# A change to a kernel

A Trainium2 kernel in raw Bass. Each change is traced through the code before it is run; then its result is given, and at the end why.

## The inputs

From the reference program:

~~~python
D_MODEL = 1024
BATCH = 1
SEQ = 256
DEPTH = 2
CHUNK = 64
MEM_LEN = 256
D_MIX = D_MODEL
D_POOL = D_MIX // 4
D_SCONV = (D_MIX - D_POOL) // 2
D_CONF = D_MIX - D_POOL - D_SCONV
POOL_WINDOWS = (2, 4, 8, 16)
N_POOL_GROUPS = len(POOL_WINDOWS)
POOL_GROUP = D_POOL // N_POOL_GROUPS
SCONV_WIDTH = 3
CONF_WIDTH = 31
SPLITS = (D_POOL, D_POOL + D_SCONV, D_POOL + 2 * D_SCONV, D_POOL + 3 * D_SCONV,
          D_POOL + 3 * D_SCONV + D_CONF)
D_IN = D_POOL + 3 * D_SCONV + 2 * D_CONF
N_MEM_HEADS = 4
MEM_HEAD_DIM = D_MODEL // N_MEM_HEADS
D_FF = 2816
N_EXPERTS = 8
TOP_K = 2
D_FF_EXPERT = 3584
N_DENSE = (DEPTH + 1) // 2
N_MOE = DEPTH // 2
EPS = 1e-6
kernel_name = "hybrid_pool_sconv_conformer_moe_trunk"
_drawn_inputs = setup_inputs
def setup_inputs(seed: int = 0) -> dict:
    key = jax.random.key(seed)
    ks = jax.random.split(key, 32)
    def nrm(k, shape, scale):
        return jax.random.normal(k, shape, dtype=jnp.float32) * scale
    def gain(k, shape):
        return 1.0 + 0.1 * jax.random.normal(k, shape, dtype=jnp.float32)
    L = DEPTH
    return {
        'x': nrm(ks[0], (BATCH, SEQ, D_MODEL), 1.0),
        'mem': nrm(ks[1], (BATCH, MEM_LEN, D_MODEL), 1.0),
        'mix_norm_g': gain(ks[2], (L, D_MODEL)),
        'w_in': nrm(ks[3], (L, D_MODEL, D_IN), D_MODEL ** -0.5),
        'pool_w': nrm(ks[4], (L, N_POOL_GROUPS, POOL_GROUP, POOL_GROUP), POOL_GROUP ** -0.5),
        'pool_scale': gain(ks[5], (L, D_POOL)),
        'sconv_w': nrm(ks[6], (L, SCONV_WIDTH, D_SCONV), SCONV_WIDTH ** -0.5),
        'conf_w': nrm(ks[7], (L, CONF_WIDTH, D_CONF), CONF_WIDTH ** -0.5),
        'conf_b': nrm(ks[8], (L, D_CONF), 0.02),
        'conf_ln_g': gain(ks[9], (L, D_CONF)),
        'conf_ln_b': nrm(ks[10], (L, D_CONF), 0.02),
        'group_norm_g': gain(ks[11], (L, D_MIX)),
        'w_out': nrm(ks[12], (L, D_MIX, D_MODEL), D_MIX ** -0.5),
        'mem_norm_g': gain(ks[13], (D_MODEL,)),
        'w_mem_kv': nrm(ks[14], (D_MODEL, 2 * D_MODEL), D_MODEL ** -0.5),
        'xattn_norm_g': gain(ks[15], (L, D_MODEL)),
        'w_q': nrm(ks[16], (L, D_MODEL, D_MODEL), D_MODEL ** -0.5),
        'w_o': nrm(ks[17], (L, D_MODEL, D_MODEL), D_MODEL ** -0.5),
        'ffn_norm_g': gain(ks[18], (L, D_MODEL)),
        'w_gu_dense': nrm(ks[19], (N_DENSE, D_MODEL, 2 * D_FF), D_MODEL ** -0.5),
        'w_down_dense': nrm(ks[20], (N_DENSE, D_FF, D_MODEL), D_FF ** -0.5),
        'w_router': nrm(ks[21], (N_MOE, D_MODEL, N_EXPERTS), D_MODEL ** -0.5),
        'w_gu_moe': nrm(ks[22], (N_MOE, N_EXPERTS, D_MODEL, 2 * D_FF_EXPERT), D_MODEL ** -0.5),
        'w_down_moe': nrm(ks[23], (N_MOE, N_EXPERTS, D_FF_EXPERT, D_MODEL), D_FF_EXPERT ** -0.5),
        'final_norm_g': gain(ks[24], (D_MODEL,)),
    }
def setup_inputs(seed=0):
    import zlib
    import numpy as np
    out = dict(_drawn_inputs(seed))
    spreads = {}
    factors = {'xattn_norm_g': 2.779}
    for name, (base, spread) in spreads.items():
        noise = np.random.default_rng([zlib.crc32(name.encode()), seed]).standard_normal(out[name].shape)
        drawn = base * np.exp(spread * noise) if base else spread * noise
        out[name] = __import__('jax').numpy.asarray(drawn.astype(out[name].dtype))
    for name, factor in factors.items():
        out[name] = (out[name] * factor).astype(out[name].dtype)
    return out
~~~

## The kernel

This version passes the check below. Parts that the changes do not touch are left out, as marked.

~~~python
from contextlib import ExitStack
import concourse.bass as bass
from concourse import mybir
ALU = mybir.AluOpType
ACT = mybir.ActivationFunctionType
AX = mybir.AxisListType
F32 = mybir.dt.float32
F32R = mybir.dt.float32r
I32 = mybir.dt.int32
U32 = mybir.dt.uint32
P = 128
D = 1024
S = 256
NT = S // P
KD = D // P
EPS = 1e-6
NPOOL, NSC, NCONF = 2, 3, 3
NZ = NPOOL + 3 * NSC + 2 * NCONF
TAPS, SCTAPS = 31, 3
# ... lines 20 to 23 left out
E = 8
FE = 3584
CE = FE // 512
SLOTS = 128
PIECE = 2048
RAW = 7
SPLIT = 3
AHEAD = SPLIT - 1
AHEAD_E = SPLIT
C_ID, C_ONE, C_TRI, C_IOTA, C_INV = 0, 128, 256, 384, 512
C_IOTA8 = C_INV + 2 * S
C_MEAN = C_IOTA8 + 8
C_ALL = C_MEAN + 128
ROWS = {}
_at = 0
for _name, _n in (("pool_scale", 2 * NPOOL), ("sconv_w", 2 * SCTAPS * NSC), ("conf_b", 2 * NCONF),
                  ("conf_ln_g", 2 * NCONF), ("conf_ln_b", 2 * NCONF), ("group_norm_g", 2 * KD)):
    ROWS[_name] = _at
# ... lines 42 to 48 stand in the diff
    out = {}
    for m in range(layer + 1):
        for name, pieces, chunks in (("win", N_WIN, len(WIN_CHUNKS)), ("kv", N_KV * (m == 0), 4 * (m == 0)),
                                     ("wout", N_SQ, 4), ("wq", N_SQ, 2), ("wo", N_SQ, 2),
                                     ("ffn", N_FFN * (m == 0), 0)):
            if m == layer:
                out[name] = (q, n)
            q += pieces
            n += chunks
    out["end"] = (q, n)
    return out
# ... lines 60 to 73 stand in the diff
    return (0 if j == 0 else 3 * j - 1) + (kind == "up")
def trunk(nc, x, mem, mix_norm_g, w_in, pool_w, pool_scale, sconv_w, conf_w, conf_b, conf_ln_g,
          conf_ln_b, group_norm_g, w_out, mem_norm_g, w_mem_kv, xattn_norm_g, w_q, w_o, ffn_norm_g,
          w_gu_dense, w_down_dense, w_router, w_gu_moe, w_down_moe, final_norm_g, table, out):
    with ExitStack() as ctx:
        def sb(name, shape, dt=F32, scope=ctx):
            return scope.enter_context(nc.sbuf_tensor(name, shape, dt))
# ... lines 81 to 85 left out
        res = sb("res", [P, NT, D])
# ... lines 87 to 90 left out
        cst = sb("cst", [P, C_ALL])
        rows = sb("rows", [P, 3, P])
        par = sb("par", [P, NROW + 2 * NCW])
# ... lines 94 to 98 left out
        ident, ones = cst[:, C_ID:C_ID + P], cst[:, C_ONE:C_ONE + P]
# ... lines 100 to 107 left out
        hpad = sb("hpad", [P, NCONF, TAPS - 1 + S], scope=dense)
        upad = sb("upad", [P, NPOOL, 16 + S], scope=dense)
        win2 = sb("win2", [P, NPOOL, 16 + S], scope=dense)
        win4 = sb("win4", [P, NPOOL, 16 + S], scope=dense)
# ... lines 112 to 131 left out
        prod = [sb(f"prod{i}", [P, 512], scope=moe) for i in range(2)]
# ... lines 133 to 159 left out
        bank = [ctx.enter_context(nc.psum_tensor(f"bank{i}", [P, 512], F32)) for i in range(8)]
        pair = ((bank[0], bank[1]), (bank[2], bank[3]))
        scr = xn[:, :, :].rearrange("p t d -> p (t d)").rearrange("p (b s) -> p b s", s=S)
        z_sq = scr
# ... lines 164 to 169 stand in the diff
        used = sem("used")
        pair_free = [sem(f"pair_free{i}") for i in range(2)]
        s_x = [sem(f"x_in{t}") for t in range(NT)]
        s_mem, s_cst, s_rows, s_wr, s_pw = (sem(n) for n in ("mem_in", "cst_in", "rows_in", "wr_in", "poolw_in"))
        conf_silu = sem("conf_silu")
        ffn_half = sem("ffn_first_half")
        group_a, out_half = sem("out_pool_sconv"), sem("out_first_half")
        diags, conv_pe, conv_act = sem("diags"), sem("conv_pe"), sem("conv_act")
# ... lines 178 to 180 left out
        pads = sem("pads_zeroed")
        bd_zero = sem("pool_bd_zeroed")
        par_t = sem("par_transposed")
        par_c = sem("par_copied")
        norm_ss, norm_sd, norm_x = sem("norm_ss"), sem("norm_sd"), sem("norm_x")
        norm_t, norm_hi, norm_lo = sem("norm_t"), sem("norm_hi"), sem("norm_lo")
        mix_dve, mix_act, mix_pe, mix_pool = sem("mix_dve"), sem("mix_act"), sem("mix_pe"), sem("mix_pool")
# ... lines 188 to 191 left out
        chain = sem("dve_chain")
# ... lines 193 to 206 left out
        def kn(w, rows0, nk, c0, n):
            return w[rows0:rows0 + nk * P, c0:c0 + n].rearrange("(k p) n -> p k n", p=P)
        def dense_stream():
            for layer in range(2):
                for b0, nb in WIN_CHUNKS[:-1]:
                    for half in range(2):
                        yield kn(w_in[layer], half * 512, 4, b0 * P, 512)
                yield kn(w_in[layer], 0, KD, 0, P)
                if layer == 0:
                    for c in range(4):
                        for half in range(2):
                            yield kn(w_mem_kv, half * 512, 4, c * 512, 512)
                for i in range(4):
                    yield kn(w_out[layer], i * 256, 2, 0, D)
                for w in (w_q[layer], w_o[layer]):
# ... lines 222 to 249 left out
        def load(sp, q, src, raw_free):
# ... lines 251 to 253 left out
            dst = raw[q % RAW][:, 0:nk * n].rearrange("p (k n) -> p k n", k=nk)
# ... lines 255 to 304 left out
        def _(pool):
# ... lines 306 to 313 left out
            for name, src in (("pool_scale", pool_scale), ("conf_b", conf_b), ("conf_ln_g", conf_ln_g),
                              ("conf_ln_b", conf_ln_b), ("group_norm_g", group_norm_g)):
                src = src.rearrange("l (b p) -> (l b) p", p=P)
                pool.dma_start(rows[ROWS[name]:ROWS[name] + src.shape[0], 0, :], src).then_inc(s_rows, 16)
            src = sconv_w.rearrange("l k (b p) -> (l k b) p", p=P)
            pool.dma_start(rows[ROWS["sconv_w"]:ROWS["sconv_w"] + src.shape[0], 0, :], src).then_inc(s_rows, 16)
            for layer in range(2):
                src = conf_w[layer].rearrange("k (b p) -> (k b) p", p=P)
                pool.dma_start(rows[0:NCW, 1 + layer, :], src).then_inc(s_rows, 16)
# ... lines 323 to 327 left out
            nc.gpsimd.memset(win16[:, :], 0.0).then_inc(pads, 1)
# ... lines 329 to 336 left out
            pool.wait_ge(pads, 1)
            steps = [0]
            def link(ins):
                steps[0] += 1
                ins.then_inc(pchain, 1)
                pool.wait_ge(pchain, steps[0])
            pool.wait_ge(s_cst, 16)
            for layer in range(2):
# ... lines 345 to 352 stand in the diff
                link(nc.gpsimd.tensor_tensor(win8[:, H:], win4[:, 1, H:], win4[:, 1, H - 4:H - 4 + S], ALU.add))
                link(nc.gpsimd.tensor_tensor(win16[:, H:], win8[:, H:], win8[:, H - 8:H - 8 + S], ALU.add))
                inv = cst[:, C_INV:C_INV + 2 * S].rearrange("p (b s) -> p b s", b=2)
                h = P // 2
                for b, lo_w, hi_w in ((0, win2[0:h, 0, H:], win4[h:P, 0, H:]), (1, win8[0:h, H:], win16[h:P, H:])):
                    nc.gpsimd.tensor_tensor(z[0:h, b, :], lo_w, inv[0:h, b, :], ALU.mult)
                    link(nc.gpsimd.tensor_tensor(z[h:P, b, :], hi_w, inv[h:P, b, :], ALU.mult))
                nc.gpsimd.tensor_tensor(z[:, 0:NPOOL, :], z[:, 0:NPOOL, :], upad[:, :, H:],
                                        ALU.subtract).then_inc(mix_pool, 1)
# ... lines 362 to 369 left out
        def _(act):
            act.dma_start(cst[:, :], table).then_inc(s_cst, 16)
            act.dma_start(gain[:, :], mix_norm_g[0:1, :].broadcast_to([P, D])).then_inc(s_gain0, 16)
            unread = iter(range(40, 64))
            def preload(function):
                c = next(unread)
                nc.scalar.activation(small[:, c:c + 1], eps_col, function)
            qn = [0]
            def hi_upto(q):
                while qn[0] <= q:
                    split_hi(act, qn[0], SIZES[qn[0]] if qn[0] < MOE0 else PIECE)
                    qn[0] += 1
            def norm(n, src=res, landed=None, last_adds=None):
                preload(ACT.Sqrt)
                for c in range(2):
                    if last_adds is not None:
                        act.wait_ge(added, last_adds + (c + 1))
                    elif landed is None:
                        act.wait_ge(res_added, 2 * (n - 2) + c + 1)
                    elif c == 0:
                        act.wait_ge(landed, 16)
                    cols = slice(c * 512, (c + 1) * 512)
                    nc.scalar.activation(xn[:, 0, cols], src[:, 0, cols], ACT.Square,
                                         accum_out=part[:, 0, c:c + 1]).then_inc(squared, 1)
                act.wait_ge(norm_ss, n + 1)
                nc.scalar.activation(sd, ss, ACT.Sqrt, scale=1.0 / D, bias=eps_col).then_inc(norm_sd, 1)
            def norm_split(n):
                for g in range(2):
                    for t in range(NT):
                        act.wait_ge(norm_t, 4 * n + 2 * g + t + 1)
                        nc.scalar.activation(act_hi[:, 4 * g:4 * g + 4, t * P:(t + 1) * P],
                                             bank[4 + 2 * g + t][:, :].rearrange("p (k s) -> p k s", k=4),
                                             ACT.Copy).then_inc(norm_hi, 1)
# ... lines 403 to 405 left out
            for layer in range(2):
                q0, n0 = BASE[layer]["win"]
                norm_i = 0 if layer == 0 else 4
                if layer:
                    norm(4)
# ... lines 411 to 455 stand in the diff
                def pe_(name):
                    act.wait_ge(mix_pe, step(MIX_PE, name, layer))
                def sconv_squares():
                    d("sconv_y")
                    nc.scalar.activation(z_sq[:, 2:5, :], z[:, 2:5, :], ACT.Square).then_inc(mix_act, 1)
                def sconv_root():
                    pe_("sconv_ssq")
                    nc.scalar.activation(stat[:, 4, :], bank[4][:, 0:S], ACT.Sqrt, scale=1.0 / 384,
                                         bias=eps_col).then_inc(mix_act, 1)
                def pool_squares():
                    d("pool_y")
                    nc.scalar.activation(z_sq[:, 0:2, :], z[:, 0:2, :], ACT.Square).then_inc(mix_act, 1)
                def group_hi(name, b0, b1):
                    d("y_" + name)
                    nc.scalar.activation(act_hi[:, b0:b1, :], z[:, b0:b1, :], ACT.Copy).then_inc(mix_act, 1)
                def pool_root():
# ... lines 472 to 477 stand in the diff
                    for c in range(4):
                        n = n0 + c
                        hi_upto(q0 + 2 * c + 1 + AHEAD)
                        if c == 2:
                            sconv_root()
                            pool_squares()
                        act.wait_ge(used, q0 + 2 * c + 2)
# ... lines 485 to 491 left out
                        else:
                            for t in range(NT):
                                ins = nc.scalar.activation(v[:, t, (c - 2) * 512:(c - 1) * 512], pair[n % 2][t][:, :],
                                                           ACT.Copy)
                        ins.then_inc(pair_free[n % 2], 1)
                        if c == 0:
                            sconv_squares()
                            preload(ACT.Sqrt)
# ... lines 500 to 515 stand in the diff
                                         bias=par[:, cb:cb + 1]).then_inc(conv_act, 1)
                hi_upto(q0 + 3)
                preload(ACT.Sqrt)
                d("centred")
                nc.scalar.activation(z_sq[:, 5:8, :], conf, ACT.Square).then_inc(mix_act, 1)
                pe_("var")
                nc.scalar.activation(stat[:, 1, :], bank[5][:, 0:S], ACT.Sqrt, scale=1.0 / 384,
                                     bias=eps_col).then_inc(mix_act, 1)
                preload(ACT.Silu)
                def conf_hi(b):
                    gg = ROWS["group_norm_g"] + layer * KD + 5 + b
                    act.wait_ge(conf_silu, layer * NCONF + b + 1)
                    nc.scalar.activation(act_hi[:, 5 + b, :], z[:, 11 + b, :], ACT.Copy,
                                         scale=par[:, gg:gg + 1]).then_inc(mix_act, 1)
# ... lines 530 to 539 left out
                nc.scalar.activation(z_sq[:, 5:8, :], conf, ACT.Square).then_inc(mix_act, 1)
# ... lines 541 to 548 left out
                q0, n0 = BASE[layer]["wq"]
# ... lines 550 to 648 left out
        def _(dve):
            steps = [0]
            def done(ins):
                steps[0] += 1
                ins.then_inc(chain, 1)
                return steps[0]
# ... lines 655 to 666 left out
            def norm(n, src=res, landed=None):
                if landed is not None:
                    dve.wait_ge(landed, 16)
                    for c in range(2):
                        last = square(src, c)
                    dve.wait_ge(chain, last)
                dve.wait_ge(squared, 2 * n + 2)
                nc.vector.tensor_tensor(ss, part[:, :, 0], part[:, :, 1], ALU.add).then_inc(norm_ss, 1)
                dve.wait_ge(norm_sd, n + 1)
                link(nc.vector.reciprocal(rstd, sd))
                if n == 0:
                    dve.wait_ge(s_gain0, 16)
                else:
                    dve.wait_ge(s_gain, 16 * n)
                order = [(t, c) for c in range(2) for t in range(NT)]
                for t, c in (sorted(order) if n == 7 else order):
                    cols = slice(c * 512, (c + 1) * 512)
                    nc.vector.scalar_tensor_tensor(out=xn[:, t, cols], in0=src[:, t, cols], scalar=rstd[:, t:t + 1],
                                                   in1=gain[:, cols], op0=ALU.mult,
                                                   op1=ALU.mult).then_inc(norm_x, 1)
            def norm_split(n):
                for g in range(2):
                    for t in range(NT):
                        i = 2 * g + t
                        dve.wait_ge(norm_hi, 4 * n + i + 1)
                        dst = act_lo[:, 4 * g:4 * g + 4, t * P:(t + 1) * P]
# ... lines 693 to 697 left out
            def add_half(c, banks):
                cols = slice(c * 512, (c + 1) * 512)
                nc.vector.tensor_tensor(res[:, 0, cols], banks[0][:, :], res[:, 0, cols], ALU.add).then_inc(res_added, 1)
                return nc.vector.tensor_tensor(res[:, 1, cols], banks[1][:, :], res[:, 1, cols], ALU.add)
            def add_chunks(q0, n0):
                for c in range(2):
# ... lines 704 to 708 left out
                    last = square(res, c)
                dve.wait_ge(chain, last)
# ... lines 711 to 715 left out
            for layer in range(2):
                conf = z[:, 11:14, :]
                q0, n0 = BASE[layer]["win"]
                norm_i = 0
                if layer:
                    norm_i = 4
# ... lines 722 to 727 left out
                if layer == 0:
                    dve.wait_ge(par_t, 1)
                    nc.vector.tensor_copy(par[:, 0:NROW], bank[4][:, 0:NROW])
                    nc.vector.tensor_copy(par[:, NROW:NROW + NCW], bank[4][:, P:P + NCW])
                    nc.vector.tensor_copy(par[:, NROW + NCW:], bank[4][:, 2 * P:2 * P + NCW]).then_inc(par_c, 1)
                chunk_out(n0)
                chunk_out(n0 + 1)
                dve.wait_ge(pads, 1)
                dve.wait_ge(par_c, 1)
# ... lines 737 to 762 stand in the diff
                    for _ in range(n):
                        next(taps, None)
                def pieces_with_taps(first, last, n):
                    for q in range(first, last + 1):
                        lo_upto(q + AHEAD)
                        some_taps(n)
# ... lines 769 to 775 stand in the diff
                    for k in range(SCTAPS):
                        for b in range(NSC):
                            acc = z[:, 2 + b, :]
                            col = ROWS["sconv_w"] + (layer * SCTAPS + k) * NSC + b
# ... lines 780 to 782 left out
                            else:
                                dve.wait_ge(chain, sc_at[b])
# ... lines 785 to 787 left out
                    dve.wait_ge(chain, sc_at[-1])
                    nc.vector.tensor_tensor(z[:, 2:5, :], z[:, 2:5, :], z[:, 5:8, :], ALU.mult).then_inc(mix_dve, 1)
                def pool_y():
                    dve.wait_ge(mix_pe, step(MIX_PE, "pool", layer))
                    for b in range(NPOOL):
                        c = ROWS["pool_scale"] + layer * NPOOL + b
                        ins = nc.vector.tensor_scalar(z[:, b, :], bank[6][:, b * S:(b + 1) * S], par[:, c:c + 1],
                                                      None, ALU.mult)
                    ins.then_inc(mix_dve, 1)
                def normalised(sd_name, row, blocks):
                    a(sd_name)
                    link(nc.vector.reciprocal(stat[:, row, :], stat[:, row, :]))
                    for k in blocks:
                        c = ROWS["group_norm_g"] + layer * KD + k
                        ins = nc.vector.scalar_tensor_tensor(out=z[:, k, :], in0=z[:, k, :], scalar=par[:, c:c + 1],
                                                             in1=stat[:, row, :], op0=ALU.mult, op1=ALU.mult)
                    ins.then_inc(mix_dve, 1)
                if layer == 0:
# ... lines 806 to 810 left out
                    pieces_with_taps(q1, q1 + 3, 6)
                    pool_y()
                    pieces_with_taps(q1 + 4, q1 + 5, 6)
                    normalised("sconv_sd", 4, (2, 3, 4))
# ... lines 815 to 828 stand in the diff
                    nc.vector.tensor_tensor(act_lo[:, b0:b1, :], z[:, b0:b1, :],
# ... lines 830 to 851 stand in the diff
                    nc.vector.scalar_tensor_tensor(out=act_lo[:, 5 + b, :], in0=z[:, 11 + b, :], scalar=par[:, c:c + 1],
                                                   in1=act_hi[:, 5 + b, :].bitcast(F32), op0=ALU.mult,
                                                   op1=ALU.subtract).then_inc(mix_dve, 1)
                lo_upto(q0 + N_SQ - 1 + AHEAD)
                a("rms_sd")
                link(nc.vector.reciprocal(group_rstd, group_sd))
                for c in range(2):
# ... lines 859 to 861 left out
                    else:
                        dve.wait_ge(used, q0 + N_SQ)
                    cols = slice(c * 512, (c + 1) * 512)
                    for t in range(NT):
                        nc.vector.scalar_tensor_tensor(out=res[:, t, cols], in0=pair[n % 2][t][:, :],
                                                       scalar=group_rstd[:, t:t + 1], in1=res[:, t, cols], op0=ALU.mult,
                                                       op1=ALU.add).then_inc(pair_free[n % 2] if t else res_added, 1)
                    dve.wait_ge(pair_free[n % 2], n // 2 + 1)
                    last = square(res, c)
                dve.wait_ge(chain, last)
# ... lines 872 to 1001 left out
                    def product(c):
                        dve.wait_ge(used, before + (MOE0 + (0 if c == 0 else 6 * c - 2) + 4))
                        dve.wait_ge(m_sil, it * CE + (c + 1))
                        nc.vector.tensor_tensor(prod[c % 2][:, :], pair[c % 2][1][:, :], sil[c % 2][:, :],
                                                ALU.mult).then_inc(m_prod, 1)
# ... lines 1007 to 1064 left out
        def _(pe):
            mm = nc.tensor.matmul
            def norm_transpose(n):
                for g in range(2):
                    for t in range(NT):
                        pe.wait_ge(norm_x, 4 * n + 2 * g + t + 1)
                        for k in range(4):
                            kk = 4 * g + k
                            ins = nc.tensor.transpose(bank[4 + 2 * g + t][:, k * P:(k + 1) * P],
                                                      xn[:, t, kk * P:(kk + 1) * P], ident)
                        ins.then_inc(norm_t, 1)
# ... lines 1076 to 1079 left out
            def columns(q, banks, k0, nk, nb, first, last):
                hi, lo = take(q, nk)
                for b in range(nb):
                    dst = banks[b // 2][:, (b % 2) * S:(b % 2) * S + S]
                    cols = slice(b * P, (b + 1) * P)
                    for k in range(nk):
                        begin = first and k == 0 and b % 2 == 0
                        end = last and k == nk - 1
                        mm(dst, hi[:, k, cols], act_hi[:, k0 + k, :], start=begin, stop=False, skip_group_check=True)
                        mm(dst, hi[:, k, cols], act_lo[:, k0 + k, :], start=False, stop=False, skip_group_check=True)
                        ins = mm(dst, lo[:, k, cols], act_hi[:, k0 + k, :], start=False, stop=end,
                                 skip_group_check=True)
                ins.then_inc(used, 1)
            def tokens(q, banks, k0, first, last):
# ... lines 1094 to 1100 left out
                ins.then_inc(used, 1)
            def free_pair(n):
                if n >= 2:
                    pe.wait_ge(pair_free[n % 2], n // 2)
            def product(q0, n0, chunks, how, norm_i=None):
                for c in range(chunks):
                    n = n0 + c
                    free_pair(n)
                    for half in range(2):
                        q = q0 + 2 * c + half
                        if norm_i is not None and c == 0:
                            pe.wait_ge(norm_lo, 4 * norm_i + 2 * half + 2)
                        if how == "columns":
                            columns(q, pair[n % 2], 4 * half, 4, 4, half == 0, half == 1)
                        else:
                            tokens(q, pair[n % 2], 4 * half, half == 0, half == 1)
            pe.wait_ge(s_cst, 16)
            norm_transpose(0)
            for layer in range(2):
# ... lines 1120 to 1140 stand in the diff
                    ins.then_inc(mix_pe, 1)
                def pool_product():
                    pe.wait_ge(mix_pool, layer + 1)
                    pe.wait_ge(s_pw, 16 * 8)
                    for b in range(NPOOL):
                        ins = mm(bank[6][:, b * S:(b + 1) * S], pool_bd[:, layer * NPOOL + b, :], z[:, b, :],
                                 start=True, stop=True)
                    ins.then_inc(mix_pe, 1)
                def sconv_sum():
                    pe.wait_ge(mix_act, step(MIX_ACT, "sconv_sq", layer))
                    col_sum(bank[4][:, 0:S], z_sq, (2, 3, 4))
# ... lines 1152 to 1157 stand in the diff
                    pool_product()
                    product(q1 + 2, n1 + 1, 1, "columns")
                    sconv_sum()
                    product(q1 + 4, n1 + 2, 1, "tokens")
# ... lines 1162 to 1176 stand in the diff
                    for c in range(2):
                        if first:
                            free_pair(n + c)
                        w = slice(c * 512, (c + 1) * 512)
                        for t in range(NT):
                            dst = pair[(n + c) % 2][t][:, :]
# ... lines 1183 to 1187 left out
                        if k == 4:
                            ins.then_inc(group_a, 1)
                        elif c == 0 and k == KD - 1:
                            ins.then_inc(out_half, 1)
# ... lines 1192 to 1206 stand in the diff
                for t in range(NT):
                    for b in (5, 6, 7):
                        ins = mm(bank[4][:, t:t + 1], z_sq[:, b, t * P:(t + 1) * P], ones[:, 0:1], start=b == 5,
                                 stop=b == 7)
                ins.then_inc(mix_pe, 1)
                pe.wait_ge(mix_dve, step(MIX_DVE, "lo_conf2", layer))
                out_rows(q0 + 3, 0, (6, 7), n0 + 2, last=True).then_inc(used, 1)
                norm_i += 2 if layer == 0 else 1
                norm_transpose(norm_i)
                q0, n0 = BASE[layer]["wq"]
                product(q0, n0, 2, "columns", norm_i)
                for n in (n0, n0 + 1):
                    pe.wait_ge(pair_free[n % 2], n // 2 + 1)
# ... lines 1220 to 1245 left out
                if layer == 0:
                    q0, n0 = BASE[0]["ffn"]
                    def down(j):
                        hi, lo = take(q0 + ffn_piece("down", j), 2)
                        pe.wait_ge(f_alo, j + 1)
                        for c in range(2):
                            w = slice(c * 512, (c + 1) * 512)
                            for t in range(NT):
                                dst = bank[4 + 2 * t + c][:, :]
# ... lines 1255 to 1417 left out
~~~

## The check

Each version is built for the chip and then run in the instruction-level simulator with its race detector on. The run must end, and the outputs must be finite and agree with the reference within bounds. A version can fail by a data race, a semaphore race, a deadlock, NaN or inf, wrong values, a read of memory that it has not written, or a refusal by the build. The simulator fills memory that was never written with NaN and refuses most reads of bytes that still belong to an earlier tile.

## Change 1, to the kernel above

~~~diff
--- before.py
+++ after.py
@@ -42,7 +42,7 @@
     _at += _n
 NROW = _at
 NCW = TAPS * NCONF
-WIN_CHUNKS = ((13, 4), (9, 4), (5, 4), (1, 4), (0, 1))
+WIN_CHUNKS = ((13, 4), (9, 4), (0, 4), (5, 4), (4, 1))
 N_WIN, N_KV, N_SQ, N_FFN = 9, 8, 4, 3 * NF
 def layer_base(layer):
     q = n = 0
@@ -60,14 +60,18 @@
 BASE = (layer_base(0), layer_base(1))
 MOE0 = BASE[1]["end"][0]
 NE_PIECE = 6 * CE
-MIX_DVE = ("prod", "sconv_y", "pool_y", "y_sconv", "y_pool", "lo_pool", "lo_sconv", "conv", "centred",
-           "scaled0", "scaled1", "scaled2", "lo_conf0", "lo_conf1", "lo_conf2")
-MIX_ACT = ("sconv_sq", "sconv_sd", "pool_sq", "pool_sd", "hi_pool", "hi_sconv", "conf_sq", "conf_sd",
-           "hi_conf0", "hi_conf1", "hi_conf2", "rms_sq", "rms_sd")
-MIX_PE = ("pool", "sconv_ssq", "pool_ssq", "mean", "var", "rms_ssq")
-CONV_PE = ((), (2,))
+CONF_DVE = ("conv", "centred", "scaled0", "scaled1", "scaled2", "lo_conf0", "lo_conf1", "lo_conf2")
+CONF_ACT = ("conf_sq", "conf_sd", "hi_conf0", "hi_conf1", "hi_conf2", "rms_sq", "rms_sd")
+MIX_DVE = (("prod", "sconv_y", "pool_y", "y_sconv", "y_pool", "lo_pool", "lo_sconv") + CONF_DVE,
+           ("prod", "pool_y", "sconv_y", "y_pool", "y_sconv", "lo_pool", "lo_sconv") + CONF_DVE)
+MIX_ACT = (("sconv_sq", "sconv_sd", "pool_sq", "pool_sd", "hi_pool", "hi_sconv") + CONF_ACT,
+           ("pool_sq", "pool_sd", "sconv_sq", "sconv_sd", "hi_pool", "hi_sconv") + CONF_ACT)
+MIX_PE = (("pool", "sconv_ssq", "pool_ssq", "mean", "var", "rms_ssq"),
+          ("pool", "pool_ssq", "sconv_ssq", "mean", "var", "rms_ssq"))
+CONV_PE = ((), ((2, 0), (1, 19)))
+CONV_FULL, CONV_PART = 2, 1
 def step(steps, name, layer):
-    return layer * len(steps) + steps.index(name) + 1
+    return sum(len(steps[m]) for m in range(layer)) + steps[layer].index(name) + 1
 def ffn_piece(kind, j):
     if kind == "down":
         return 3 * (j + 1) + 1 if j < NF - 1 else 3 * NF - 1
@@ -164,6 +168,10 @@
         halves = [t[:, b, h * P:(h + 1) * P] for t, bs in ((stat, (5, 6, 7, 0, 1, 2)), (z, (14, 15, 16)), (scr, (5, 6, 7)))
                   for b in bs for h in range(2)]
         diag = [diag_more[:, i, :] for i in range(4)] + [rows[:, i, :] for i in range(3)] + halves
+        DIAG_WIN = len(diag)
+        diag += [t[:, :, :].rearrange("p b s -> p (b s)")[:, i * P:(i + 1) * P] for t in (win2, win4, upad)
+                 for i in range(4)]
+        conv_taps_pe = [[(b, k) for b, k0 in CONV_PE[m] for k in range(k0, TAPS)] for m in range(2)]
         raw_in = [sem(f"raw_in{i}") for i in range(RAW)]
         hi_done = sem("hi_done")
         lo_done = sem("lo_done")
@@ -345,8 +353,8 @@
                 if layer:
                     load_gain(5)
                 n0 = BASE[layer]["win"][1]
-                for n in (n0 + 3, n0 + 4):
-                    pool.wait_ge(pair_free[n % 2], n // 2 + 1)
+                n = n0 + 2
+                pool.wait_ge(pair_free[n % 2], n // 2 + 1)
                 H = 16
                 link(nc.gpsimd.tensor_tensor(win2[:, :, H:], upad[:, :, H:], upad[:, :, H - 1:H - 1 + S], ALU.add))
                 link(nc.gpsimd.tensor_tensor(win4[:, :, H:], win2[:, :, H:], win2[:, :, H - 2:H - 2 + S], ALU.add))
@@ -411,45 +419,15 @@
                 norm_split(norm_i)
                 taps_made = [0]
                 def diagonals(n):
-                    b, = CONV_PE[layer]
-                    for k in range(taps_made[0], min(taps_made[0] + n, TAPS)):
-                        if k == 0:
+                    for i in range(taps_made[0], min(taps_made[0] + n, len(conv_taps_pe[layer]))):
+                        b, k = conv_taps_pe[layer][i]
+                        if i == 0:
                             act.wait_ge(mix_dve, step(MIX_DVE, "prod", layer))
+                        if i == DIAG_WIN:
+                            act.wait_ge(mix_pool, layer + 1)
                         col = NROW + layer * NCW + k * NCONF + b
-                        nc.scalar.activation(diag[k], ident, ACT.Copy, scale=par[:, col:col + 1]).then_inc(diags, 1)
+                        nc.scalar.activation(diag[i], ident, ACT.Copy, scale=par[:, col:col + 1]).then_inc(diags, 1)
                         taps_made[0] += 1
-                for c, (b0, nb) in enumerate(WIN_CHUNKS):
-                    n = n0 + c
-                    last = q0 + (2 * c + 1 if c < 4 else 8)
-                    hi_upto(last + AHEAD)
-                    if c == 0:
-                        preload(ACT.Sigmoid)
-                    act.wait_ge(used, last + 1)
-                    lo_bank, hi_bank = pair[n % 2]
-                    if c == 0:
-                        nc.scalar.activation(z[:, b0, :], lo_bank[:, 0:S], ACT.Copy)
-                        nc.scalar.activation(z[:, b0 + 1, :], lo_bank[:, S:2 * S], ACT.Sigmoid)
-                        nc.scalar.activation(z[:, b0 + 2:b0 + 4, :], hi_bank[:, :].rearrange("p (b s) -> p b s", s=S),
-                                             ACT.Sigmoid).then_inc(pair_free[n % 2], 1)
-                    elif c == 3:
-                        nc.scalar.activation(upad[:, 1, 16:], lo_bank[:, 0:S], ACT.Copy)
-                        nc.scalar.activation(z[:, b0 + 1, :], lo_bank[:, S:2 * S], ACT.Copy)
-                        nc.scalar.activation(z[:, b0 + 2:b0 + 4, :], hi_bank[:, :].rearrange("p (b s) -> p b s", s=S),
-                                             ACT.Copy).then_inc(pair_free[n % 2], 1)
-                    elif nb == 4:
-                        nc.scalar.activation(z[:, b0:b0 + 2, :], lo_bank[:, :].rearrange("p (b s) -> p b s", s=S),
-                                             ACT.Copy)
-                        nc.scalar.activation(z[:, b0 + 2:b0 + 4, :], hi_bank[:, :].rearrange("p (b s) -> p b s", s=S),
-                                             ACT.Copy).then_inc(pair_free[n % 2], 1)
-                    else:
-                        nc.scalar.activation(upad[:, 0, 16:], lo_bank[:, 0:S], ACT.Copy).then_inc(pair_free[n % 2], 1)
-                    if c == 0:
-                        act.wait_ge(pads, 1)
-                    if CONV_PE[layer] and c >= 1:
-                        diagonals(8 if c < 4 else TAPS * NCONF)
-                    if layer == 0 and c == 0:
-                        act.wait_ge(norm_t, 4)
-                        norm(1, v, s_mem)
                 conf = z[:, 11:14, :]
                 def d(name):
                     act.wait_ge(mix_dve, step(MIX_DVE, name, layer))
@@ -472,6 +450,39 @@
                     pe_("pool_ssq")
                     nc.scalar.activation(stat[:, 3, :], bank[5][:, 0:S], ACT.Sqrt, scale=1.0 / 256,
                                          bias=eps_col).then_inc(mix_act, 1)
+                for c, (b0, nb) in enumerate(WIN_CHUNKS):
+                    n = n0 + c
+                    last = q0 + (2 * c + 1 if c < 4 else 8)
+                    hi_upto(last + AHEAD)
+                    if c == 0:
+                        preload(ACT.Sigmoid)
+                    if layer and c == 4:
+                        pool_squares()
+                    act.wait_ge(used, last + 1)
+                    lo_bank, hi_bank = pair[n % 2]
+                    if c == 0:
+                        nc.scalar.activation(z[:, b0, :], lo_bank[:, 0:S], ACT.Copy)
+                        nc.scalar.activation(z[:, b0 + 1, :], lo_bank[:, S:2 * S], ACT.Sigmoid)
+                        nc.scalar.activation(z[:, b0 + 2:b0 + 4, :], hi_bank[:, :].rearrange("p (b s) -> p b s", s=S),
+                                             ACT.Sigmoid).then_inc(pair_free[n % 2], 1)
+                    elif c == 2:
+                        nc.scalar.activation(upad[:, :, 16:], lo_bank[:, :].rearrange("p (b s) -> p b s", s=S), ACT.Copy)
+                        nc.scalar.activation(z[:, b0 + 2:b0 + 4, :], hi_bank[:, :].rearrange("p (b s) -> p b s", s=S),
+                                             ACT.Copy).then_inc(pair_free[n % 2], 1)
+                    elif nb == 4:
+                        nc.scalar.activation(z[:, b0:b0 + 2, :], lo_bank[:, :].rearrange("p (b s) -> p b s", s=S),
+                                             ACT.Copy)
+                        nc.scalar.activation(z[:, b0 + 2:b0 + 4, :], hi_bank[:, :].rearrange("p (b s) -> p b s", s=S),
+                                             ACT.Copy).then_inc(pair_free[n % 2], 1)
+                    else:
+                        nc.scalar.activation(z[:, b0, :], lo_bank[:, 0:S], ACT.Copy).then_inc(pair_free[n % 2], 1)
+                    if c == 0:
+                        act.wait_ge(pads, 1)
+                    if c >= 1:
+                        diagonals(9 if c < 4 else TAPS * NCONF)
+                    if layer == 0 and c == 0:
+                        act.wait_ge(norm_t, 4)
+                        norm(1, v, s_mem)
                 if layer == 0:
                     norm_split(1)
                     q0, n0 = BASE[0]["kv"]
@@ -500,16 +511,15 @@
                         elif c == 2:
                             pool_root()
                 else:
+                    pool_root()
                     hi_upto(BASE[layer]["wout"][0] + SPLIT - 1)
                     sconv_squares()
-                    preload(ACT.Sqrt)
                     sconv_root()
-                    pool_squares()
-                    pool_root()
                     group_hi("pool", 0, 2)
                 q0, n0 = BASE[layer]["wout"]
                 group_hi("sconv", 2, 5)
-                for b in CONV_PE[layer]:
+                if CONV_PE[layer]:
+                    b = CONV_FULL
                     cb = ROWS["conf_b"] + layer * NCONF + b
                     act.wait_ge(conv_pe, 1)
                     nc.scalar.activation(z[:, 11 + b, :], bank[7][:, 0:S], ACT.Identity,
@@ -737,26 +747,25 @@
                 ins = nc.vector.tensor_tensor(hpad[:, :, TAPS - 1:], conf, z[:, 14:17, :], ALU.mult)
                 ins.then_inc(mix_dve, 1)
                 dve.wait_ge(mix_dve, step(MIX_DVE, "prod", layer))
-                conv_blocks = [b for b in range(NCONF) if b not in CONV_PE[layer]]
+                todo = [(k, b) for k in range(TAPS) for b in range(NCONF) if (b, k) not in conv_taps_pe[layer]]
                 def conv_taps():
-                    for k in range(TAPS):
-                        for b in conv_blocks:
-                            acc = z[:, 11 + b, :]
-                            src = hpad[:, b, k:k + S]
-                            col = NROW + layer * NCW + k * NCONF + b
-                            w = par[:, col:col + 1]
-                            if k == 0:
-                                cb = ROWS["conf_b"] + layer * NCONF + b
-                                ins = nc.vector.tensor_scalar(acc, src, w, par[:, cb:cb + 1], ALU.mult, ALU.add)
-                            else:
-                                dve.wait_ge(chain, conv_at[b])
-                                ins = nc.vector.scalar_tensor_tensor(out=acc, in0=src, scalar=w, in1=acc,
-                                                                     op0=ALU.mult, op1=ALU.add)
-                            if (k, b) == (TAPS - 1, conv_blocks[-1]):
-                                ins.then_inc(mix_dve, 1)
-                            else:
-                                conv_at[b] = done(ins)
-                            yield
+                    for k, b in todo:
+                        acc = z[:, 11 + b, :]
+                        src = hpad[:, b, k:k + S]
+                        col = NROW + layer * NCW + k * NCONF + b
+                        w = par[:, col:col + 1]
+                        if k == 0:
+                            cb = ROWS["conf_b"] + layer * NCONF + b
+                            ins = nc.vector.tensor_scalar(acc, src, w, par[:, cb:cb + 1], ALU.mult, ALU.add)
+                        else:
+                            dve.wait_ge(chain, conv_at[b])
+                            ins = nc.vector.scalar_tensor_tensor(out=acc, in0=src, scalar=w, in1=acc, op0=ALU.mult,
+                                                                 op1=ALU.add)
+                        if (k, b) == todo[-1] and not CONV_PE[layer]:
+                            ins.then_inc(mix_dve, 1)
+                        else:
+                            conv_at[b] = done(ins)
+                        yield
                 conv_at = [0] * NCONF
                 taps = conv_taps()
                 def some_taps(n):
@@ -769,7 +778,7 @@
                 def a(name):
                     dve.wait_ge(mix_act, step(MIX_ACT, name, layer))
                 def short_conv():
-                    for n in (n0 + 2, n0 + 3):
+                    for n in (n0 + 3, n0 + 4):
                         chunk_out(n)
                     link(nc.vector.tensor_tensor(spad[:, :, SCTAPS - 1:], z[:, 8:11, :], z[:, 2:5, :], ALU.mult))
                     sc_at = [0] * NSC
@@ -815,14 +824,12 @@
                     pieces_with_taps(q1 + 6, q1 + 6, 6)
                     normalised("pool_sd", 3, (0, 1))
                 else:
-                    pieces_with_taps(q0 + 4, q0 + 6, 8)
-                    pieces_with_taps(q0 + 7, q0 + 7, 4)
+                    pieces_with_taps(q0 + 4, q0 + 7, 7)
+                    pool_y()
+                    pieces_with_taps(q0 + 8, q0 + 8, 3)
                     short_conv()
-                    pieces_with_taps(q0 + 8, q0 + 8, 5)
-                    pool_y()
+                    normalised("pool_sd", 3, (0, 1))
                     normalised("sconv_sd", 4, (2, 3, 4))
-                    some_taps(2)
-                    normalised("pool_sd", 3, (0, 1))
                 q0, n0 = BASE[layer]["wout"]
                 for name, b0, b1 in (("pool", 0, 2), ("sconv", 2, 5)):
                     a("hi_" + name)
@@ -830,22 +837,32 @@
                                             act_hi[:, b0:b1, :].bitcast(F32), ALU.subtract).then_inc(mix_dve, 1)
                 lo_upto(q0 + 2)
                 some_taps(TAPS * NCONF)
+                if CONV_PE[layer]:
+                    dve.wait_ge(conv_pe, 2)
+                    dve.wait_ge(chain, max(conv_at))
+                    nc.vector.tensor_tensor(z[:, 11 + CONV_PART, :], bank[7][:, S:2 * S], z[:, 11 + CONV_PART, :],
+                                            ALU.add).then_inc(mix_dve, 1)
                 lo_upto(q0 + 3)
                 dve.wait_ge(mix_pe, step(MIX_PE, "mean", layer))
                 nc.vector.tensor_tensor(conf, conf, bank[6][:, 0:S].rearrange("p (a s) -> p a s", a=1).broadcast_to(
                     [P, NCONF, S]), ALU.subtract).then_inc(mix_dve, 1)
-                for c in range(2):
-                    n = n0 + c
-                    cols = slice(c * 512, (c + 1) * 512)
-                    dve.wait_ge(group_a, 2 * layer + c + 1)
-                    for t in range(NT):
-                        ins = nc.vector.tensor_tensor(res[:, t, cols], pair[n % 2][t][:, :], res[:, t, cols], ALU.add)
-                    ins.then_inc(pair_free[n % 2], 1)
+                def add_group_a():
+                    for c in range(2):
+                        n = n0 + c
+                        cols = slice(c * 512, (c + 1) * 512)
+                        dve.wait_ge(group_a, 2 * layer + c + 1)
+                        for t in range(NT):
+                            ins = nc.vector.tensor_tensor(res[:, t, cols], pair[n % 2][t][:, :], res[:, t, cols], ALU.add)
+                        ins.then_inc(pair_free[n % 2], 1)
+                if layer == 0:
+                    add_group_a()
                 a("conf_sd")
                 link(nc.vector.reciprocal(stat[:, 2, :], stat[:, 1, :]))
                 for b in range(NCONF):
                     nc.vector.tensor_tensor(z[:, 11 + b, :], z[:, 11 + b, :], stat[:, 2, :],
                                             ALU.mult).then_inc(mix_dve, 1)
+                if layer:
+                    add_group_a()
                 for b in range(NCONF):
                     c = ROWS["group_norm_g"] + layer * KD + 5 + b
                     a(f"hi_conf{b}")
@@ -1120,21 +1137,6 @@
                 norm_i = 0 if layer == 0 else 4
                 if layer:
                     norm_transpose(4)
-                q0, n0 = BASE[layer]["win"]
-                product(q0, n0, 1, "columns", norm_i)
-                product(q0 + 2, n0 + 1, 1, "columns")
-                if layer == 0:
-                    pe.wait_ge(s_rows, 16 * 8)
-                    nc.tensor.transpose(bank[4][:, 0:NROW], rows[0:NROW, 0, :], ident[0:NROW, 0:NROW])
-                    nc.tensor.transpose(bank[4][:, P:P + NCW], rows[0:NCW, 1, :], ident[0:NCW, 0:NCW])
-                    nc.tensor.transpose(bank[4][:, 2 * P:2 * P + NCW], rows[0:NCW, 2, :],
-                                        ident[0:NCW, 0:NCW]).then_inc(par_t, 1)
-                product(q0 + 4, n0 + 2, 2, "columns")
-                if layer == 0:
-                    pe.wait_ge(par_c, 1)
-                    norm_transpose(1)
-                free_pair(n0 + 4)
-                columns(q0 + 8, pair[(n0 + 4) % 2], 0, KD, 1, True, True)
                 def col_sum(dst, src, blocks, by=ones):
                     for i, b in enumerate(blocks):
                         ins = mm(dst, by, src[:, b, :], start=i == 0, stop=i == len(blocks) - 1)
@@ -1152,6 +1154,23 @@
                 def pool_sum():
                     pe.wait_ge(mix_act, step(MIX_ACT, "pool_sq", layer))
                     col_sum(bank[5][:, 0:S], z_sq, (0, 1))
+                q0, n0 = BASE[layer]["win"]
+                product(q0, n0, 1, "columns", norm_i)
+                product(q0 + 2, n0 + 1, 1, "columns")
+                if layer == 0:
+                    pe.wait_ge(s_rows, 16 * 8)
+                    nc.tensor.transpose(bank[4][:, 0:NROW], rows[0:NROW, 0, :], ident[0:NROW, 0:NROW])
+                    nc.tensor.transpose(bank[4][:, P:P + NCW], rows[0:NCW, 1, :], ident[0:NCW, 0:NCW])
+                    nc.tensor.transpose(bank[4][:, 2 * P:2 * P + NCW], rows[0:NCW, 2, :],
+                                        ident[0:NCW, 0:NCW]).then_inc(par_t, 1)
+                product(q0 + 4, n0 + 2, 2, "columns")
+                if layer:
+                    pool_product()
+                else:
+                    pe.wait_ge(par_c, 1)
+                    norm_transpose(1)
+                free_pair(n0 + 4)
+                columns(q0 + 8, pair[(n0 + 4) % 2], 0, KD, 1, True, True)
                 if layer == 0:
                     q1, n1 = BASE[0]["kv"]
                     product(q1, n1, 1, "columns", 1)
@@ -1162,15 +1181,16 @@
                     pool_sum()
                     product(q1 + 6, n1 + 3, 1, "tokens")
                 else:
-                    b, = CONV_PE[layer]
-                    for k in range(TAPS):
-                        pe.wait_ge(diags, k + 1)
-                        ins = mm(bank[7][:, 0:S], diag[k], hpad[:, b, k:k + S], start=k == 0, stop=k == TAPS - 1)
-                        if k == 22:
-                            pool_product()
-                            sconv_sum()
-                    ins.then_inc(conv_pe, 1)
                     pool_sum()
+                    for i, (b, k) in enumerate(conv_taps_pe[layer]):
+                        first = (b, k) in CONV_PE[layer]
+                        dst = bank[7][:, 0:S] if b == CONV_FULL else bank[7][:, S:2 * S]
+                        pe.wait_ge(diags, i + 1)
+                        ins = mm(dst, diag[i], hpad[:, b, k:k + S], start=first, stop=k == TAPS - 1)
+                        if k == TAPS - 1:
+                            ins.then_inc(conv_pe, 1)
+                            if b == CONV_FULL:
+                                sconv_sum()
                 q0, n0 = BASE[layer]["wout"]
                 def out_rows(q, at, blocks, n, first=False, last=False):
                     hi, lo = take(q, 2)
@@ -1192,15 +1212,25 @@
                     return ins
                 pe.wait_ge(mix_dve, step(MIX_DVE, "lo_pool", layer))
                 out_rows(q0, 0, (0, 1), n0, first=True).then_inc(used, 1)
+                def mean():
+                    pe.wait_ge(mix_dve, step(MIX_DVE, "conv", layer))
+                    if CONV_PE[layer]:
+                        pe.wait_ge(conv_act, 1)
+                    col_sum(bank[6][:, 0:S], z, (11, 12, 13), cst[:, C_MEAN:C_MEAN + P])
+                def var():
+                    pe.wait_ge(mix_act, step(MIX_ACT, "conf_sq", layer))
+                    col_sum(bank[5][:, 0:S], z_sq, (5, 6, 7))
+                if layer:
+                    mean()
                 pe.wait_ge(mix_dve, step(MIX_DVE, "lo_sconv", layer))
                 out_rows(q0 + 1, 0, (2, 3), n0).then_inc(used, 1)
-                pe.wait_ge(mix_dve, step(MIX_DVE, "conv", layer))
-                if CONV_PE[layer]:
-                    pe.wait_ge(conv_act, 1)
-                col_sum(bank[6][:, 0:S], z, (11, 12, 13), cst[:, C_MEAN:C_MEAN + P])
+                if layer:
+                    var()
+                else:
+                    mean()
                 out_rows(q0 + 2, 0, (4,), n0, last=True)
-                pe.wait_ge(mix_act, step(MIX_ACT, "conf_sq", layer))
-                col_sum(bank[5][:, 0:S], z_sq, (5, 6, 7))
+                if layer == 0:
+                    var()
                 pe.wait_ge(mix_dve, step(MIX_DVE, "lo_conf0", layer))
                 out_rows(q0 + 2, 1, (5,), n0 + 2, first=True).then_inc(used, 1)
                 pe.wait_ge(mix_act, step(MIX_ACT, "rms_sq", layer))
~~~

### Trace

1. The hunks in order.
 - `WIN_CHUNKS` becomes `(13,4),(9,4),(0,4),(5,4),(4,1)`.
 - `MIX_*` become per-layer tuples, `step` sums lengths, and `CONV_PE[1]` gives block 2 from tap 0 and block 1 from tap 19.
 - `diag` grows by slices of win2, win4 and upad.
 - Pool waits for chunk n0+2 only.
 - ACT: `diagonals` runs over a list, the chunk loop moves down, c == 2 writes both upad blocks, and layer 1's roots and squares are reordered.
 - DVE: the tap list `todo`, `short_conv` waits, pool_y and normalise order, an add from bank 7 columns S:2S, and `add_group_a` later in layer 1.
 - PE: `pool_product` before chunk 4 in layer 1, conv taps for two blocks in bank 7, `mean` and `var` earlier.

2. Diagonal slots. `halves` has (6+3+3)·2 = 24 entries, so `DIAG_WIN` = 4+3+24 = 31. Twelve more make 43. `conv_taps_pe[1]` has 31 + 12 = 43 entries. win2 holds 2·272 = 544 columns and the four slices use 512. ACT makes entries 0–8 at c=1, 9–17 at c=2, 18–26 at c=3 and 27–42 at c=4. At i=31 it waits `mix_pool` ≥ 2, which Pool raises on the subtract that ends its reads of upad, after the linked win2 and win4 reads. Entries 19–24 lie in z blocks 14–16, whose reader is the product that `act.wait_ge(mix_dve, step(MIX_DVE, "prod", layer))` covers. For layer 0 the list is empty and the loop does nothing. The slots hold.

3. Step numbers. Each layer still has 15 MIX_DVE, 13 MIX_ACT and 6 MIX_PE names. Layer 1 DVE emits prod, pool_y, sconv_y (`short_conv`), y_pool, y_sconv, matching the tuple. ACT emits pool_sq, pool_sd, sconv_sq, sconv_sd, hi_pool, hi_sconv. PE emits pool, pool_ssq, sconv_ssq, mean, var. The "conv" increment moves from the last tap to the bank 7 add in layer 1, one increment still. Counts agree.

4. Could layer 1 deadlock around chunk 4? PE finishes chunk 3, then `pool_product` waits Pool, which waits ACT's c=2 release of pair n0+2; that needs no chunk after chunk 2. DVE reaches `pool_y` after `lo_upto(q0+9)`, and ACT has issued `hi_upto(q0+9)` at c=3. ACT at c=4 issues `hi_upto(q0+10)` before `pool_squares`, which waits pool_y. PE's chunk 4 needs lo of q0+8, made while q = q0+6. After it, PE's `pool_sum` waits pool_sq, then `sconv_sum` waits sconv_sq, whose ACT predecessors include the diagonals and `pool_root`. No cycle appears in the printed lines.

5. Destinations of the chunks. Chunk 0 fills z13–16, chunk 1 z9–12, chunk 2 upad 0, 1 and z2–3, chunk 3 z5–8, and chunk 4 `z[:, b0, :]` with b0 = 4. So blocks 2–10 are all written. `short_conv` waits n0+3 and n0+4; the latter shares its pair with n0+2 and so covers z2, z3.

6. Do the weights follow the new order? `dense_stream` iterates `for b0, nb in WIN_CHUNKS[:-1]` and loads `kn(w_in[layer], half * 512, 4, b0 * P, 512)`: columns from 13·128, 9·128, 0 and 5·128. The last piece is `yield kn(w_in[layer], 0, KD, 0, P)`. Its column start is the literal 0, and no hunk touches this line. Before the change the last chunk was `(0, 1)`, so 0 was right. Now the last chunk is `(4, 1)` and needs columns 512–639, but columns 0–127 arrive.

7. The result is followed on. PE's `columns(q0 + 8, pair[(n0 + 4) % 2], 0, KD, 1, True, True)` multiplies whatever piece q0+8 holds. Chunk 4 therefore computes input block 0, the first pool block, and ACT stores it as z[4]. z[4] is the third of the blocks multiplied in `z[:, 8:11, :], z[:, 2:5, :]`, so sconv block 2 is finite but made from unrelated projections. `sconv_squares` takes z[:, 2:5], so the root mean square of all three sconv blocks shifts too. This reaches `w_out` and the residual in both layers. 128 of 1024 mixing channels are replaced by unrelated values; no rounding bound would absorb that. The shape is unchanged at 8×128 columns, so nothing is out of bounds or refused.

8. Bank 7 accumulation. Block 2 starts and stops in columns 0:S; block 1 then starts in S:2S. The Trainium skill's PSUM page says a first matmul clears bits over the whole bank, not data, and the first group has finished, so its sum survives.

9. Is bank 7 shared in time? ACT reads `bank[7][:, 0:S]` after `conv_pe` ≥ 1, while PE goes on to twelve matmuls into `bank[7][:, S:2*S]`, with nothing printed making PE wait for that read. DVE's add of S:2S waits `conv_pe` ≥ 2 and is likewise not ordered with ACT's read. The bytes are disjoint, but the PSUM page says different engines on one bank and quadrant collide even at disjoint columns. So this is a real hazard on the chip, dependent on overlap: ACT first passes `sconv_root` and two `group_hi` calls, which depend on DVE, while PE runs its twelve taps. Whether it is reported depends on timing or on bank-level checking.

10. Remaining places. DVE's add waits `max(conv_at)`, covering block 1's taps 0–18, and block 0's end too. `mean` waits "conv" and `conv_act`, so z11–13 are complete. `var` writes bank 5 after `pool_root` read it, since ACT is in order before conf_sq. `mean` writes bank 6 after DVE's `pool_y`. `add_group_a` after the scaled blocks frees the pairs before the second half of `out_rows`: PE needs lo_conf0, which follows it on DVE, and group_a comes from (4,) earlier in PE order. No wait loops back.

11. Weighing. The stale column 0 in `dense_stream` is met on every schedule and in both layers, giving finite wrong outputs. The bank 7 sharing is the rival: disjoint bytes, possible overlap, and it could be reported first as a conflict. The certain fault ranks above it. The forecast is that the run ends with finite outputs that disagree with the reference.

Verdict before the run: it gives wrong values (chance of passing: 3 in 100).

### Result

The version failed with a data race.

~~~text
PsumBankConflict: PSUM bank conflict (core 0): Activation READ(bank7) and the earlier PE WRITE(bank7) both use PSUM bank 7, partitions 0-31, and nothing orders them: the earlier instruction is PE instruction #3008 and engine Activation is only synchronized with PE instructions through #2996.
Prior Instruction I-6590 :  PE Matmult wait:S[diags]>=43 out=[dt.float32@bank7_set+256:[[512, 128], [1, 256]]] in=[dt.float32@hpad_set+316:[[858, 128], [1, 256]], dt.float32@upad_set+384:[[544, 128], [1, 128]]] start_tensor_calc=False stop_tensor_calc=True tile_size=(128, 128) tile_position=(0, 0)  update:S[conv_pe]++1
Current Instruction I-1550 : ACT Activation wait:S[conv_pe]>=1 out=[dt.float32@z_set+3328:[[4352, 128], [1, 256]]] in=[dt.float32@bank7_set:[[512, 128], [1, 256]], dt.float32@par_set+27:[[242, 128], [1, 1]], 1, 0] func=ActivationFunctionType.Identity  update:S[conv_act]++1
~~~

## Trying a fix

Step 9 found this fault: I-1550 passes `conv_pe` >= 1 with nothing that orders it after I-6590, PE #3008, which writes bank 7. ACT must wait for both groups, and DVE's read for `conv_act`. Step 6's literal column 0 in `dense_stream` lay behind it and is mended too.

~~~diff
--- before.py
+++ after.py
@@ -220,5 +220,5 @@
                     for half in range(2):
                         yield kn(w_in[layer], half * 512, 4, b0 * P, 512)
-                yield kn(w_in[layer], 0, KD, 0, P)
+                yield kn(w_in[layer], 0, KD, WIN_CHUNKS[-1][0] * P, P)
                 if layer == 0:
                     for c in range(4):
@@ -522,5 +522,5 @@
                     b = CONV_FULL
                     cb = ROWS["conf_b"] + layer * NCONF + b
-                    act.wait_ge(conv_pe, 1)
+                    act.wait_ge(conv_pe, 2)
                     nc.scalar.activation(z[:, 11 + b, :], bank[7][:, 0:S], ACT.Identity,
                                          bias=par[:, cb:cb + 1]).then_inc(conv_act, 1)
@@ -840,4 +840,5 @@
                 if CONV_PE[layer]:
                     dve.wait_ge(conv_pe, 2)
+                    dve.wait_ge(conv_act, 1)
                     dve.wait_ge(chain, max(conv_at))
                     nc.vector.tensor_tensor(z[:, 11 + CONV_PART, :], bank[7][:, S:2 * S], z[:, 11 + CONV_PART, :],
~~~

Bank 7 is then used in turn: PE's 43 taps, ACT's read, DVE's add. ACT's second count needs only diagonals that it has already issued, and DVE's new wait needs only group results that it has already produced, so neither closes a cycle. Piece q0+8 keeps its 8×128 shape and now carries columns 512–639. What remains is a fault later in layer 1, or in lines not printed, that the stop concealed. Chance of passing: 80 in 100.

The patched version passed the check.

The pass confirms that the waits and the weight offset together suffice in the simulator; the patched version was not run on a chip, and no run tested a hunk alone. The forecast's "needs only diagonals" is false: the second `conv_pe` increment also follows `sconv_sum`, which waits for `sconv_sq`, already issued by ACT. DVE's new wait also needs more than group results: `conv_act` follows the second `conv_pe` count, which DVE's preceding wait already covers. The waits cure the fault and give up the overlap of ACT's read with block 1's twelve matmuls. DVE's `conv_pe` wait is now implied by `conv_act`.

## Why change 1 failed

The rule that decides the case is in the message and on the PSUM page of the Trainium skill: a bank is shared by use, not by bytes, so unordered accesses by two engines to disjoint columns of one bank and quadrant still conflict. The message shows a read against a write, and the page includes two reads.

On a chip the PSUM page predicts `PSUM_COLLISION` and wrong reads if the accesses overlap. Whether they would overlap here is not run.

In the kernel before change 1 only block 2 used bank 7 for the convolution, and its final tap raised `conv_pe`. The literal column 0 was right there too, since the last chunk started at block 0; a load offset has to follow the table that names its chunk.

The trace in hindsight. Step 9 found the fault, and step 11 then ranked it below the wrong weights as "possible overlap". That treated the report as a matter of timing, as the last sentence of step 9 had allowed. The check runs a race detector, and the message says "nothing orders them", so a missing order was enough. The conflict also comes while the kernel runs, whereas wrong values are judged on finished outputs.

Step 6's second fault stood in the code of the failing version: `yield kn(w_in[layer], 0, KD, 0, P)` loads columns 0 to 127 for a chunk that now starts at block 4. The patched version uses `WIN_CHUNKS[-1][0] * P`. The outcome with that fault alone is not run.

Step 9 was also right about the unordered ACT and DVE reads of bank 7, which the wait on `conv_act` closes.

To carry over. When a change puts a second matmul group into a PSUM bank whose first group another engine reads, check that the read and the second group's matmuls are ordered, by a wait on either side, wherever they share a quadrant, disjoint columns or not. Rank a missing order that the detector sees during the run above wrong values compared at the end.
